# A change to a kernel

A Trainium2 kernel in raw Bass. Each change is traced through the code before it is run; then its result is given, and at the end why.

## The inputs

From the reference program:

~~~python
D_MODEL = 1024
BATCH = 1
SEQ = 256
DEPTH = 2
POOL_WIDTH = D_MODEL // 4
POOL_WINDOWS = (2, 4, 8, 16)
POOL_GROUPS = len(POOL_WINDOWS)
POOL_GROUP_DIM = POOL_WIDTH // POOL_GROUPS
CONV_WIDTH = D_MODEL // 4
CONV_K = 3
HEAD_DIM = 64
ATTN_HEADS = 8
ATTN_WIDTH = ATTN_HEADS * HEAD_DIM
ROPE_DIM = HEAD_DIM // 4
ROPE_THETA = 500000.0
MOBA_BLOCK = 256
MOBA_TOPK = 3
Q_CHUNK = 32
N_BRANCH = 3
IN_WIDTH = POOL_WIDTH + 3 * CONV_WIDTH + 3 * ATTN_WIDTH + N_BRANCH * D_MODEL
D_FF = -(-8 * D_MODEL // (3 * 256)) * 256
EPS = 1e-6
NEG = -1e30
POS_OFFSET_MAX = 1024
CHUNK = 64
Q_BLOCK = 128
MLA_HEADS = 8
DIFF_HEADS = 4
FOX_HEADS = 4
D_MIX = (MLA_HEADS + DIFF_HEADS + FOX_HEADS) * HEAD_DIM
MLA_Q_RANK = 384
MLA_KV_RANK = 256
MLA_NOPE = 64
MLA_ROPE = 32
MLA_V = HEAD_DIM
DIFF_QK = HEAD_DIM // 2
DIFF_V = HEAD_DIM
DIFF_ROT = DIFF_QK // 4
DIFF_W = DIFF_HEADS * HEAD_DIM
FOX_W = FOX_HEADS * HEAD_DIM
N_EXPERTS = 16
N_GROUPS = 4
GROUP_SIZE = N_EXPERTS // N_GROUPS
def setup_inputs(seed=0):
    out = dict(first_inputs(seed))
    for name, value in second_inputs(seed + 1).items():
        if name != "x":
            out[name + "_2"] = value
    return out
def setup_inputs(seed=0):
    import zlib
    import numpy as np
    out = dict(_drawn_inputs(seed))
    spreads = {}
    factors = {'q_norm_w': 4.896,
     'k_norm_w': 3.933,
     'mla_q_norm_g_2': 8.0,
     'mla_kv_norm_g_2': 6.269,
     'diff_lam_q1_2': 3.51,
     'diff_lam_k1_2': 6.007,
     'diff_subln_g_2': 2.831}
    for name, (base, spread) in spreads.items():
        noise = np.random.default_rng([zlib.crc32(name.encode()), seed]).standard_normal(out[name].shape)
        drawn = base * np.exp(spread * noise) if base else spread * noise
        out[name] = jnp.asarray(drawn.astype(out[name].dtype))
    for name, factor in factors.items():
        out[name] = (out[name] * factor).astype(out[name].dtype)
    return out
~~~

## The kernel

This version passes the check below. Parts that the changes do not touch are left out, as marked.

~~~python
from contextlib import ExitStack
import numpy as np
import concourse.bass as bass
from concourse import mybir
F32 = mybir.dt.float32
F32R = mybir.dt.float32r
I32 = mybir.dt.int32
ALU = mybir.AluOpType
ACT = mybir.ActivationFunctionType
AX = mybir.AxisListType
P = 128
T = 256
D = 1024
KD = D // P
NT = T // P
LAYERS = 2
COLS = 512
# ... lines 18 to 23 left out
ROT = 16
# ... lines 25 to 70 left out
IN2 = 2212
CQ, CKV, KR = 384, 256, 32
# ... lines 73 to 76 left out
NE, FE = 16, 512
ALPHA = (2 * LAYERS) ** 0.25
CAP = 64
# ... lines 80 to 91 left out
GROUP = 8
# ... lines 93 to 108 left out
    def __init__(self, sem, per, prime=0, per2=0):
        self.sem, self.per, self.prime, self.per2 = sem, per, prime, per2
    def at(self, l, k):
        return self.sem, l * self.per + (k + self.prime)
    def at2(self, l, k):
        return self.sem, l * self.per2 + (k + self.prime + LAYERS * self.per)
# ... lines 115 to 136 left out
def constants():
# ... lines 138 to 151 left out
    def rows(a):
        return np.ascontiguousarray(np.broadcast_to(a.reshape(-1), (P, a.size)))
    fold = (np.arange(P)[:, None] % 32 == np.arange(NE)[None, :]).astype(np.float32)
    return {"c_fold": fold, "c_ident": ident, "c_mask": mask, "c_mask2": mask2, "c_tri": tri, "c_count": count.reshape(P, 2 * T),
            "c_slot": rows(np.tile(np.arange(1, CAP + 1), 2).astype(np.float32)), "c_freq": rows(freq), "c_order": rows(order), "c_lam": rows(lam)}
def program(nc, A, out):
    with ExitStack() as top:
        def sb(name, shape, dt=F32, ctx=top):
            return ctx.enter_context(nc.sbuf_tensor(name, shape, dt))
        def sem(name):
            return top.enter_context(nc.semaphore(name))
        def counted(name, per, prime=0, per2=0):
            return Count(sem(name), per, prime, per2)
        gp = top.enter_context(nc.psum_tensor("gp", [P, 2, NT, COLS], F32))
        mp = top.enter_context(nc.psum_tensor("mp", [P, 4, COLS], F32))
        raw = sb("raw", [P, RAW, UNITS])
        halves = ExitStack()
        whi = sb("whi", [P, SPLIT, UNITS], F32R, ctx=halves)
        wlo = sb("wlo", [P, SPLIT, UNITS], F32R, ctx=halves)
        halves.close()
        raw_deep = sb("raw_deep", [P, 2 * SPLIT, UNITS])
        x = sb("x", [P, NT, D])
        turned = ExitStack()
        xt_hi = sb("xt_hi", [P, KD, T], F32R, ctx=turned)
        xt_lo = sb("xt_lo", [P, KD, T], F32R, ctx=turned)
        turned.close()
        xfs = ExitStack()
        xf = sb("xf", [P, KD, T], ctx=xfs)
        xfs.close()
        xg_first = sb("xg_first", [P, KD, GROUP * CAP])
# ... lines 182 to 199 left out
        one = ExitStack()
        acc = sb("acc", [P, 2, D], ctx=one)
        grow = sb("grow", [P, 2, D], ctx=one)
# ... lines 203 to 205 left out
        crows = sb("crows", [KD, P], ctx=one)
        cact = sb("cact", [P, KD], ctx=one)
        csig = sb("csig", [P, KD], ctx=one)
        qkw = sb("qkw", [P, LAYERS, 2, HD], ctx=one)
        poolw = sb("poolw", [P, LAYERS, 2, P], ctx=one)
        modc = sb("modc", [P, 6, KD], ctx=one)
        scol = sb("scol", [P, 2, KD], ctx=one)
        mix = ExitStack()
# ... lines 214 to 227 left out
        mix.close()
        ffn = ExitStack()
# ... lines 230 to 233 left out
        xn2 = sb("xn2", [P, NT, D], ctx=ffn)
        ffn.close()
        one.close()
        two = ExitStack()
        lnw = sb("lnw", [P, 2, D], ctx=two)
        mask2 = sb("mask2", [P, 3 * P], ctx=two)
        tri = sb("tri", [P, P], ctx=two)
        centred = ExitStack()
        cen = sb("cen", [P, NT, D], ctx=centred)
        centred.close()
        h_lo = sb("h_lo", [P, NT, D], F32R, ctx=two)
# ... lines 245 to 251 left out
        rw = sb("rw", [P, KD, 32], ctx=two)
# ... lines 253 to 255 left out
        cgc = sb("cgc", [P, CQ + CKV], ctx=two)
        subc = sb("subc", [P, HD], ctx=two)
        lamt = sb("lamt", [P, 2, DW], ctx=two)
        lame = sb("lame", [P, 2], ctx=two)
        nlam = sb("nlam", [P, 1], ctx=two)
# ... lines 261 to 267 stand in the diff
        rt1 = sb("rt1", [P, NT * MH * KR], ctx=latent)
        rt2 = sb("rt2", [P, NT * MH * KR], ctx=latent)
        latent.close()
        xg_second = sb("xg_second", [P, KD, GROUP * CAP], ctx=two)
# ... lines 272 to 282 left out
        gs = sb("gs", [P, 8], ctx=two)
        gr = sb("gr", [P, 8], ctx=two)
        den = sb("den", [P, NT], ctx=two)
        dg = sb("dg", [P, NT, NE], ctx=two)
# ... lines 287 to 292 stand in the diff
        km = sb("km", [P, NT, MH, MQ], ctx=heads)
        vm = sb("vm", [P, NT, MH, HD], ctx=heads)
        fq = sb("fq", [P, NT, FH, FW], ctx=heads)
        fk = sb("fk", [P, NT, FH, FW], ctx=heads)
        od = sb("od", [P, NT, DH * HD], ctx=heads)
        qkt = sb("qkt", [P, 2, 4 * P], ctx=heads)
        sc2 = sb("sc2", [P, 3, 3 * P], ctx=heads)
        pt2 = sb("pt2", [P, 3 * P], ctx=heads)
# ... lines 301 to 314 stand in the diff
        o = u[:, :, 0:COLS]
        stationary = {"xt": (xt_hi, xt_lo), "bt": (bt_hi, bt_lo), "at": (at_hi, at_lo)}
        landed = [counted(f"landed{i}", 16 * G_LAYER // RAW, 0, 16 * (S2_MOE // RAW + TURNS)) for i in range(RAW)]
        raw_read = [counted(f"raw_read{i}", G_LAYER // RAW, 1, S2_MOE // RAW + TURNS) for i in range(RAW)]
# ... lines 319 to 323 left out
        w_used = counted("w_used", S_LAYER, SPLIT, S2_LAYER)
# ... lines 325 to 340 left out
        tr_done = counted("tr_done", X_LAYER - 1, 0, X2_LAYER)
        ft_ready = counted("ft_ready", FT_LAYER)
        ft_hi = counted("ft_hi", X_LAYER, 0, X2_H)
# ... lines 344 to 399 left out
        silu2_done = counted("silu2_done", 0, 0, NE)
        ab2_ready = counted("ab2_ready", 0, 0, NE)
        ab2_turned = counted("ab2_turned", 0, 0, NE)
        abt_taken = counted("abt_taken", 0, 0, NE)
# ... lines 404 to 407 left out
        y_taken = counted("y_taken", 0, 0, 4)
# ... lines 409 to 413 left out
        pick_ready = counted("pick_ready", 0, 0, NT * NE // GROUP)
        gathered = counted("gathered", 0, 0, 2 * KD)
        xg_dve = counted("xg_dve", 0, 0, KD // 2 + KD)
        xg_act = counted("xg_act", 0, 0, KD // 2)
        hh_ready = counted("hh_ready", 0, 0, 2)
# ... lines 419 to 424 stand in the diff
        ag_ready = counted("ag_ready", 0, 0, NE)
        yx_ready = counted("yx_ready", 0, 0, NE)
        y_done = counted("y_done", 0, 0, 1)
        out_done = sem("out_done")
# ... lines 429 to 433 left out
        def weights(item, l):
            kind, n = item
            if kind == "ada":
                vec, i = divmod(n % (6 * ADA), ADA)
                return A["w_ada"][(l + 1) % LAYERS if n >= 6 * ADA else l, 2 * P * i:2 * P * (i + 1), D * vec:D * (vec + 1)], 2, D
# ... lines 439 to 442 left out
            if n < S_BR + 2:
                return A[("p_pool", "p_conv")[n - S_BR]][l, :, :], 2, D
# ... lines 445 to 455 left out
            return A["w_down"][l, P * first:P * (first + units), :], units, D
        def weights2(s, l):
            if s < S2_UQ:
                j, h = divmod(s, 2)
                wide = min(COLS, IN2 - COLS * j)
# ... lines 461 to 468 left out
        def expert_weights(l, e, i):
            if i < 4:
                rows = A["exp_w_gate_2" if i % 2 == 0 else "exp_w_up_2"][l, e, 4 * P * (i // 2):4 * P * (i // 2 + 1), :]
                return rows.rearrange("(k p j) n -> p k (j n)", p=P, j=2)
# ... lines 473 to 490 left out
        def early(n):
            part = raw[:, n] if n < RAW else raw_deep[:, n - RAW]
            return parts_of(part, 2, D)
# ... lines 494 to 499 left out
        def job_operands(j):
            if j < MH:
                return qm[:, :, j, :], km[:, :, j, :], vm[:, :, j, :], MQ ** -0.5, mask2
            if j < MH + 2 * DH:
                i = j - MH
                return (pr[:, :, C_DQ + DW * i:C_DQ + DW * (i + 1)], pr[:, :, C_DK + DW * i:C_DK + DW * (i + 1)],
                        pr[:, :, C_DV + HD * (i // 2):C_DV + HD * (i // 2 + 1)], DW ** -0.5, mask2)
            i = j - MH - 2 * DH
            return fq[:, :, i, :], fk[:, :, i, :], pr[:, :, C_FV + HD * i:C_FV + HD * (i + 1)], HD ** -0.5, mask
        MOD_BANK = (0, 1, 0, 2, 0, 2)
        bank_gu, bank_y, bank_tr, bank_xg = gp[:, 0, 0, :], gp[:, 0, 1, :], gp[:, 1, 0, :], gp[:, 1, 1, :]
        small = bank_tr
        first_banks = (bank_xg, bank_tr, bank_y, bank_gu, bank_xg, bank_tr, bank_y, bank_xg)
        assert NE == 2 * GROUP and KD == GROUP and GROUP * CAP == COLS
        abt = sg2
# ... lines 515 to 579 left out
        def _(pool):
# ... lines 581 to 593 left out
            for l in range(LAYERS):
                pool.wait_ge(*x_final.at(l, 0))
                for i, vec in enumerate((2, 5)):
                    pool.dma_start(grow[:, i, :],
                                   A["b_ada"][l, D * vec:D * (vec + 1)].partition_broadcast(P)).then_inc(grow_in.sem, 16)
# ... lines 599 to 631 left out
        def _(act):
            for l in range(LAYERS):
                rows = ((A["b_ada"][l], PC_BADA, 48), (A["norm1_w"][l], PC_N1, KD), (A["norm2_w"][l], PC_N2, KD),
# ... lines 635 to 640 left out
            act.activation(csig[:, :], mp[:, 2, 0:KD], ACT.Sigmoid).then_inc(csig_ready, 1)
            act.wait_ge(x_in, 16)
            for l in range(LAYERS):
                def split(s, l=l):
# ... lines 645 to 648 left out
                    act.activation(slot(whi, s % SPLIT, units, cols), slot(raw, g % RAW, units, cols),
                                   ACT.Copy).then_inc(hi_done.sem, 1)
                def high_plain(bank, f, dst):
                    act.wait_ge(*tr_done.at(l, f))
                    act.activation(dst, chunks(mp[:, bank, :]), ACT.Copy).then_inc(ft_hi.sem, 1)
                def high(f, dst):
                    act.wait_ge(*ft_ready.at(l, ft_index(f) + 1))
                    act.activation(dst, chunks(ft[:, f % 2, :]), ACT.Copy).then_inc(ft_hi.sem, 1)
# ... lines 657 to 659 left out
                def normalise(xn, i):
                    for t in range(NT):
                        act.activation(xn[:, t, :], x[:, t, :], ACT.Square, accum_out=ssq[:, t:t + 1]).then_inc(sq_done.sem, 1)
                    root(i, NT)
                    act.wait_ge(*rr_ready.at(l, i + 1))
                    for t in range(NT):
                        act.activation(xn[:, t, :], x[:, t, :], ACT.Copy, scale=rr[:, t:t + 1]).then_inc(xn_ready.sem, 1)
                def take_w_in(j):
                    act.wait_ge(*w_used.at(l, JOB_END[j] + 1))
                    if j < 5:
                        act.activation(u[:, 0, COLS * j:COLS * (j + 1)], gp[:, j % 2, 0, :], ACT.Copy).then_inc(pair_free[j % 2].sem, 1)
                    else:
                        act.activation(gl[:, :, COLS * (j - 5):COLS * (j - 4)], gp[:, j % 2, :, :], ACT.Copy).then_inc(pair_free[j % 2].sem, 2)
# ... lines 673 to 681 left out
                for s in range(10):
# ... lines 683 to 688 left out
                    if s == 5:
                        act.wait_ge(*pair_free[0].at(l, 2))
                        act.wait_ge(*pair_free[1].at(l, 2))
                        for t in range(NT):
                            act.activation(gl[:, t, 0:D], u[:, t, 0:D], ACT.Square).then_inc(sq_done.sem, 1)
                    if s == 6:
                        root(1, 2 * NT * HEADS)
                for i in range(12):
# ... lines 697 to 699 left out
                    if i == 0:
                        act.wait_ge(*qkt_done.at(l, 1))
                        for b in range(4):
                            dst = (qt, kt)[b // 2][:, 2 * (b % 2):2 * (b % 2) + 2, :]
                            act.activation(dst, chunks(mp[:, b, :]), ACT.Copy).then_inc(qkt_taken.sem, 1)
                    if i == 1:
                        act.wait_ge(*pct_done.at(l, 1))
                        for b, dst in enumerate((pp[:, :, PAD:PAD + T], zp[:, :, PAD:PAD + T], bg[:, :, :])):
                            act.activation(dst, chunks(mp[:, b, :]), ACT.Copy).then_inc(pct_taken.sem, 1)
                    h = i - 2
                    if 0 <= h < HEADS:
                        act.wait_ge(*s_max.at(l, h + 1))
                        for t, (a, b) in enumerate(((0, P), (P, 3 * P))):
                            act.activation(sc[:, h % 2, a:b], sc[:, h % 2, a:b], ACT.Exp, bias=nmax[:, h % 2, t:t + 1],
                                           accum_out=rsum[:, h % 2, t:t + 1]).then_inc(e_done.sem, 1)
                    h = i - 3
                    if 0 <= h < HEADS:
                        act.wait_ge(*pt_done.at(l, h + 1))
                        act.activation(pt[:, :], mp[:, 2, 0:3 * P], ACT.Copy).then_inc(pt_taken.sem, 1)
# ... lines 719 to 737 left out
                for s in range(S_FF, S_DOWN):
# ... lines 739 to 741 left out
                    if r == 2:
# ... lines 743 to 748 left out
                        act.activation(sg[:, :, 0:wide], gp[:, q % 2, :, 0:wide], ACT.Silu).then_inc(silu_done.sem, 1)
# ... lines 750 to 761 left out
            for l in range(LAYERS):
                def split(s, l=l):
# ... lines 764 to 767 left out
                    act.activation(slot(whi, s % SPLIT, units, cols), parts_of(part, units, cols),
                                   ACT.Copy).then_inc(hi_done.sem, 1)
                def high(bank, f, dst, n=2):
                    act.wait_ge(*tr_done.at2(l, f + 1))
                    act.activation(dst, mp[:, bank, 0:T * n].rearrange("p (k t) -> p k t", k=n), ACT.Copy).then_inc(ft_hi.sem, 1)
# ... lines 773 to 775 left out
                def take(q, dst):
                    act.wait_ge(*w_used.at2(l, job2_end(q) + 1))
                    act.activation(dst, gp[:, q % 2, 0, 0:dst.shape[-1]], ACT.Copy).then_inc(pair_free[q % 2].sem, 1)
# ... lines 779 to 783 left out
                for s in range(S2_UQ):
                    split(s + 2)
                    if s % 2:
                        j = s // 2
                        take(j, pr[:, 0, COLS * j:min(COLS * (j + 1), IN2)])
                    if s == 3:
                        act.wait_ge(*pair_free[0].at2(l, 2))
                        act.wait_ge(*pair_free[1].at2(l, 2))
                        for t in range(NT):
                            act.activation(rt1[:, 0:CQ], pr[:, t, 0:CQ], ACT.Square, accum_out=lsum4[:, t:t + 1]).then_inc(mla_sq.sem, 1)
                            act.activation(rt2[:, 0:CKV], pr[:, t, CQ:CQ + CKV], ACT.Square, accum_out=lsum4[:, 2 + t:3 + t]).then_inc(mla_sq.sem, 1)
# ... lines 795 to 812 left out
                for i in range(AJ + 4):
                    if i < AJ:
                        act.wait_ge(*t2_done.at2(l, i + 1))
                        w = job_width(i)
                        act.activation(qkt[0:w, i % 2, :], mp[0:w, 0, :], ACT.Copy).then_inc(t2_taken.sem, 1)
                    j = i - 2
                    if 0 <= j < AJ:
# ... lines 820 to 822 left out
                        for t, (a, b) in enumerate(((0, P), (P, 3 * P))):
                            act.activation(sc2[:, j % 3, a:b], sc2[:, j % 3, a:b], ACT.Exp, bias=nmax2[:, j % 3, t:t + 1],
                                           accum_out=rsum2[:, j % 3, t:t + 1]).then_inc(e2_done.sem, 1)
                    j = i - 3
                    if 0 <= j < AJ:
                        act.wait_ge(*p2_done.at2(l, j + 1))
                        act.activation(pt2[:, :], mp[:, 2, 0:3 * P], ACT.Copy).then_inc(p2_taken.sem, 1)
# ... lines 830 to 835 left out
                for b in (1, 3):
                    act.wait_ge(*tr_done.at2(l, X2_H + b + 1))
                    act.activation(xf[:, 2 * b:2 * b + 2, :], chunks(mp[:, b, :]), ACT.Copy).then_inc(xf_act.sem, 1)
                act.wait_ge(*h_ready.at2(l, 2))
                for t in range(NT):
                    act.activation(h_hi[:, t, :], x[:, t, :], ACT.Copy).then_inc(hh_ready.sem, 1)
                act.wait_ge(*logits_done.at2(l, 1))
                act.activation(rsc[:, :, :], small[:, 0:NT * NE].rearrange("p (t n) -> p t n", t=NT), ACT.Sigmoid).then_inc(rsc_ready.sem, 1)
                def last_use(e, i):
                    _, _, read, before = ring2(unit_at(e, i))
# ... lines 846 to 859 stand in the diff
                        act.activation(xg[0][:, c, :], first_banks[c], ACT.Copy).then_inc(xg_act.sem, 1)
                    silu_x(0)
                    for e in range(1, NE):
                        take_turned(e - 1)
                        silu_x(e)
                        result(e - 1)
                    take_turned(NE - 1)
                    result(NE - 1)
                    for c in (silu2_done, abt_taken):
                        act.sem_inc(c.sem, NE)
# ... lines 870 to 879 stand in the diff
                dense = act.value_load(dense_i[0:1, 0:1], min_val=0, max_val=1)
                with act.If(dense == 0):
                    gathered_experts()
                with act.Else():
# ... lines 884 to 892 left out
        def _(dve):
# ... lines 894 to 901 left out
            def ada(n, g, l, lk):
# ... lines 903 to 906 left out
                w, a = slot(raw, g % RAW, 2, D), acc[:, vec % 2, :]
# ... lines 908 to 923 left out
            def split2(s, l):
# ... lines 925 to 927 left out
                dve.tensor_tensor(slot(wlo, s % SPLIT, units, cols), parts_of(part, units, cols),
                                  slot(whi, s % SPLIT, units, cols).bitcast(F32), ALU.subtract).then_inc(read.sem, 1)
            for l in range(LAYERS):
                def lk(ins):
                    link(ins, l * CHAIN)
                def angles():
# ... lines 934 to 944 left out
                    lk(dve.tensor_scalar(angk[:, :, :, :], angk[:, :, :, :], nearest, None, ALU.subtract))
# ... lines 946 to 984 left out
                def split(s, l=l):
# ... lines 986 to 988 left out
                    dve.tensor_tensor(slot(wlo, s % SPLIT, units, cols), slot(raw, g % RAW, units, cols),
                                      slot(whi, s % SPLIT, units, cols).bitcast(F32), ALU.subtract).then_inc(raw_read[g % RAW].sem, 1)
# ... lines 991 to 996 left out
                def take_mod(vec, l=l):
# ... lines 998 to 1003 left out
                    else:
                        src = gp[:, 0, vec, 0:KD] if l == 0 and vec < 2 else mp[:, MOD_BANK[vec], 0:KD]
                        dve.tensor_tensor(modc[:, vec, :], src, pcol[:, l, KD * vec:KD * (vec + 1)], ALU.add).then_inc(mod_taken.sem, 1)
                def norm_columns(i, vec, l=l):
                    dve.wait_ge(*mod_taken.at(l, vec + 2))
                    at = (PC_N1, PC_N2)[i]
                    lk(dve.scalar_tensor_tensor(out=scol[:, i, :], in0=modc[:, vec + 1, :], scalar=1.0,
                                                in1=pcol[:, l, at:at + KD], op0=ALU.add, op1=ALU.mult))
# ... lines 1012 to 1018 left out
                def row_norm(i):
                    dve.wait_ge(*sq_done.at(l, 2 * i + 2))
                    dve.tensor_scalar(rv[:, 0:NT], ssq[:, :], 1.0 / D, EPS, ALU.mult, ALU.add).then_inc(rv_ready.sem, 1)
                    rsqrt(i, NT)
                def low(f, hi, lo):
                    dve.wait_ge(*ft_hi.at(l, f + 1))
                    dve.tensor_tensor(lo, chunks(ft[:, f % 2, :]), hi.bitcast(F32), ALU.subtract).then_inc(ft_lo.sem, 1)
# ... lines 1026 to 1030 left out
                def lows(f0, n, dst, c0, bank0=0):
                    hi, lo = dst
                    for b in range(n):
                        c = c0 + 2 * b
                        dve.wait_ge(*ft_hi.at(l, f0 + b + 1))
                        dve.tensor_tensor(lo[:, c:c + 2, :], chunks(mp[:, bank0 + b, :]), hi[:, c:c + 2, :].bitcast(F32),
                                          ALU.subtract).then_inc(ft_lo.sem, 1)
# ... lines 1038 to 1056 left out
                def take_w_in(j):
                    dve.wait_ge(*w_used.at(l, JOB_END[j] + 1))
                    dve.tensor_copy(u[:, 1, COLS * j:COLS * (j + 1)], gp[:, j % 2, 1, :]).then_inc(pair_free[j % 2].sem, 1)
                def qk_norm_rope(stage):
                    qk = u[:, :, 0:2 * COLS].rearrange("p t (h d) -> p t h d", d=HD)
                    n = 2 * NT * HEADS
                    half = ROT // 2
# ... lines 1064 to 1133 left out
                def merge(b, n):
# ... lines 1135 to 1139 left out
                    dve.tensor_tensor(m if b == 0 else gate, gp[:, q % 2, :, :], gate, ALU.mult).then_inc(pair_free[q % 2].sem, 2)
# ... lines 1141 to 1145 left out
                def residual(q, n, i, tmp):
                    dve.wait_ge(*w_used.at(l, JOB_END[q] + 1))
                    gb = grow[:, i, COLS * n:COLS * (n + 1)].unsqueeze(1).broadcast_to((P, NT, COLS))
                    dve.tensor_tensor(tmp, gp[:, q % 2, :, :], gb, ALU.mult).then_inc(pair_free[q % 2].sem, 2)
# ... lines 1150 to 1231 left out
                for s in range(S_FF, S_DOWN):
# ... lines 1233 to 1239 left out
                    if r == 3:
# ... lines 1241 to 1243 left out
                        dve.tensor_tensor(ab[:, :, 0:wide], gp[:, q % 2, :, 0:wide], sg[:, :, 0:wide], ALU.mult).then_inc(ab_ready.sem, 1)
# ... lines 1245 to 1273 left out
            def layer_norm(src, roots, rows, lk, paired=False):
# ... lines 1275 to 1283 left out
                dve.wait_ge(*rows)
# ... lines 1285 to 1305 left out
            for l in range(LAYERS):
                def lk(ins):
                    link(ins, l * CHAIN2 + (base2 + CHAIN2))
                def spread(f0, units, dst):
                    hi, lo = dst
                    for b, n in enumerate(units):
                        c = 2 * b
                        dve.wait_ge(*ft_hi.at2(l, f0 + (b + 1)))
                        dve.tensor_tensor(lo[:, c:c + n, :], mp[:, b, 0:T * n].rearrange("p (k t) -> p k t", k=n),
                                          hi[:, c:c + n, :].bitcast(F32), ALU.subtract).then_inc(ft_lo.sem, 1)
# ... lines 1316 to 1361 left out
                lk(dve.tensor_tensor(fz[:, :, :], pr[:, :, C_FF:C_FF + FH], fbc[:, :].unsqueeze(1).broadcast_to((P, NT, FH)), ALU.add))
# ... lines 1363 to 1366 left out
                lk(dve.tensor_tensor(nlam[:, :], lame[:, 1:2], lame[:, 0:1], ALU.subtract))
                lk(dve.tensor_tensor(nlam[:, :], nlam[:, :], lami[:, :], ALU.subtract))
                dve.wait_ge(*fl_ready.at2(l, 1))
                lk(dve.tensor_scalar(fz[:, :, :], fz[:, :, :], 0.0, None, ALU.min))
                dve.tensor_tensor(fz[:, :, :], fz[:, :, :], fl[:, :, :], ALU.subtract).then_inc(logf_ready.sem, 1)
                for s in range(S2_UQ, S2_OUT):
# ... lines 1373 to 1377 left out
                    else:
                        for t in range(NT):
                            kv = gp[:, q % 2, t, :].rearrange("p (h d) -> p h d", h=4)
# ... lines 1381 to 1386 left out
                kr = pr[:, :, C_KR:C_KR + KR].unsqueeze(2)
# ... lines 1388 to 1390 left out
                for c in (C_DQ, C_DK):
                    rotate(pr[:, :, c:c + 2 * DH * DW].rearrange("p t (h d) -> p t h d", d=DW)[:, :, :, 0:DROT], 2, 2 * DH, DROT)
                dve.sem_inc(diff_ready.sem, 1)
                up = HD ** 0.5
                for dst, c in ((fq, C_FQ), (fk, C_FK)):
                    lk(dve.tensor_copy(dst[:, :, :, 0:HD], pr[:, :, c:c + FH * HD].rearrange("p t (h d) -> p t h d", d=HD)))
# ... lines 1397 to 1402 left out
                for i in range(AJ + 4):
                    j = i - 1
                    if 0 <= j < AJ:
                        scale, m = job_operands(j)[3:]
# ... lines 1407 to 1409 left out
                        lk(dve.scalar_tensor_tensor(out=sc2[:, j % 3, :], in0=mp[:, 1, 0:3 * P], scalar=scale,
# ... lines 1411 to 1442 left out
                for s in range(S2_OUT, S2_MOE):
                    if s + 2 < S2_MOE:
                        split2(s + 2, l)
                    if s % 2 == (S2_OUT + 1) % 2:
# ... lines 1447 to 1450 left out
                        dve.scalar_tensor_tensor(out=xs, in0=xs, scalar=ALPHA, in1=gp[:, q % 2, :, :], op0=ALU.mult, op1=ALU.add).then_inc(x2_sum.sem, 1)
# ... lines 1452 to 1458 left out
                def beats(dst, v):
# ... lines 1460 to 1464 left out
                    lk(dve.tensor_tensor(e_, vj, vi, ALU.is_gt))
# ... lines 1466 to 1472 left out
                for t in range(NT):
                    dve.wait_ge(*hh_ready.at2(l, t + 1))
                    dve.tensor_tensor(h_lo[:, t, :], x[:, t, :], h_hi[:, t, :].bitcast(F32), ALU.subtract).then_inc(hl_ready.sem, 1)
# ... lines 1476 to 1493 left out
                lk(dve.tensor_scalar(many[:, :], many[:, :], float(CAP), None, ALU.is_gt))
# ... lines 1495 to 1497 left out
                def select(group):
                    if group:
                        dve.wait_ge(*gathered.at2(l, KD * group))
                    shape = (P, GROUP, CAP)
                    for t in range(NT):
                        dve.tensor_tensor(pick[:, t, :].rearrange("p (r n) -> p r n", r=GROUP),
                                          slots[:, 0:CAP].unsqueeze(1).broadcast_to(shape),
                                          key[:, t, GROUP * group:GROUP * (group + 1)].unsqueeze(2).broadcast_to(shape),
                                          ALU.is_equal).then_inc(pick_ready.sem, 1)
                select(0)
                def select_gates(e):
                    if e:
                        dve.wait_ge(*ax_turned.at2(l, e))
                    for t in range(NT):
                        ins = dve.tensor_scalar(place[:, t, :], slots[:, :], key[:, t, e:e + 1], dg[:, t, e:e + 1],
                                                ALU.is_equal, ALU.mult)
                    ins.then_inc(place_ready.sem, 1)
                def take_tokens(group, c, bank):
                    dve.wait_ge(*gathered.at2(l, KD * group + c + 1))
                    dve.tensor_copy(xg[group][:, c, :], bank).then_inc(xg_dve.sem, 1)
                def gate_up(e):
# ... lines 1519 to 1534 stand in the diff
                        for j in range(2):
                            ins = dve.scalar_tensor_tensor(out=by_pairs(cen[:, t, :], j), in0=in_pairs(x[:, t, :], j), scalar=ALPHA,
                                                           in1=by_pairs(y, j), op0=ALU.mult, op1=ALU.add)
                            ins.then_inc(y_taken.sem, 1)
                    dve.wait_ge(*y_taken.at2(l, 4))
# ... lines 1540 to 1544 left out
                def every_expert():
# ... lines 1546 to 1554 left out
                    with dve.Fori(0, NE) as e:
                        dve.wait_ge(*silu2_done.at2(l, e + 1))
                        for t in range(NT):
                            ins = dve.scalar_tensor_tensor(out=ab2[:, t, :], in0=gp[:, 1, t, :], scalar=dg[:, t, bass.ds(e, 1)],
                                                           in1=sg2[:, t, :], op0=ALU.mult, op1=ALU.mult)
# ... lines 1560 to 1562 left out
                        ins.then_inc(ab2_ready.sem, 1)
                        dve.wait_ge(*down_done.at2(l, e + 1))
                        for n in range(2):
                            ys = cen[:, :, COLS * n:COLS * (n + 1)]
# ... lines 1567 to 1573 stand in the diff
                dense = dve.value_load(dense_i[0:1, 0:1], min_val=0, max_val=1)
                with dve.If(dense == 0):
                    gathered_experts()
                with dve.Else():
# ... lines 1578 to 1583 left out
        def _(pe):
# ... lines 1585 to 1590 left out
            pe.transpose(mp[:, 2, 0:KD], crows[:, :], ident[0:KD, 0:KD]).then_inc(c_turned, 1)
# ... lines 1592 to 1594 left out
            def sum_mod(vec, l):
# ... lines 1596 to 1600 left out
                else:
                    bank = gp[:, 0, vec, :] if l == 0 and vec < 2 else mp[:, MOD_BANK[vec % 6], :]
                    for c in range(KD):
                        mm = pe.matmul(bank[:, c:c + 1], a[:, P * c:P * (c + 1)], ones[:, 0:1], start=True, stop=True)
                mm.then_inc(acc_read.sem, 1)
            for l in range(LAYERS):
                def product(s):
# ... lines 1608 to 1611 left out
                    for q, c0, wide, parts, first, last, name in group_jobs(s):
# ... lines 1613 to 1615 left out
                        for t in range(NT):
                            ts = slice(P * t, P * (t + 1))
                            for n, (unit, chunk) in enumerate(parts):
                                for m, (a, w) in enumerate(((a_hi, w_hi), (a_hi, w_lo), (a_lo, w_hi))):
                                    mm = pe.matmul(gp[:, q % 2, t, 0:wide], a[:, chunk, ts], w[:, unit, c0:c0 + wide],
# ... lines 1621 to 1647 left out
                def scores(h):
                    if h >= 2:
                        pe.wait_ge(*s_max.at(l, h - 1))
                    r, c = slice(HD * (h % 2), HD * (h % 2) + HD), h // 2
# ... lines 1652 to 1749 left out
            for l in range(LAYERS):
                def multiply(s, q, units, cols, chunk0, src, first, last):
# ... lines 1752 to 1757 left out
                    for t in range(NT):
                        ts = slice(P * t, P * (t + 1))
                        for unit in range(units):
                            for m, (a, w) in enumerate(((a_hi, w_hi), (a_hi, w_lo), (a_lo, w_hi))):
                                mm = pe.matmul(gp[:, q % 2, t, 0:cols], a[:, chunk0 + unit, ts], w[:, unit, :],
# ... lines 1763 to 1788 left out
                for b in range(3):
                    turn(b, pr, 2 * P * b, 2 if b < 2 else 1).then_inc(tr_done.sem, 1)
# ... lines 1791 to 1862 left out
                for c in range(KD):
# ... lines 1864 to 1878 left out
                def gather(group, c, bank):
                    if c == 0:
                        pe.wait_ge(*pick_ready.at2(l, NT * (group + 1)))
                    for t in range(NT):
                        for h in (h_hi, h_lo):
                            mm = pe.matmul(bank, h[:, t, P * c:P * (c + 1)], pick[:, t, :],
                                           start=t == 0 and h is h_hi, stop=t == 1 and h is h_lo)
                    mm.then_inc(gathered.sem, 1)
                def side_by_side(e, i, a, chunk0, column0, order, bank, first, last):
# ... lines 1888 to 1892 left out
                    for c in range(4):
                        for n, (w, read) in enumerate(units):
                            columns = slice(CAP * order[n], CAP * (order[n] + 1))
                            mm = pe.matmul(bank[columns, :], a[:, chunk0 + c, column0:column0 + CAP], w[:, c, :],
# ... lines 1897 to 1899 left out
                def gate_up(e, half):
                    side_by_side(e, 2 * half, xg[e // GROUP], 4 * half, CAP * (e % GROUP), (1, 0), bank_gu, half == 0, half == 1)
                def down(e):
                    pe.wait_ge(*ag_ready.at2(l, e + 1))
                    for i in range(4, 6):
                        part, there, read, before = ring2(unit_at(e, i))
                        pe.wait_ge(*there.at2(l, 16 * (before + 1)))
                        w = parts_of(part, 2, D)
                        for c in range(2):
                            chunk = 2 * (i - 4) + c
                            for n in range(2):
                                mm = pe.matmul(bank_y[CAP * n:CAP * (n + 1), :], ag[:, CAP * chunk:CAP * (chunk + 1)], w[:, c, COLS * n:COLS * (n + 1)],
                                               start=chunk == 0, stop=chunk == 3)
                        mm.then_inc(read.sem, 1)
                def turn_gathered(e):
                    pe.wait_ge(*ax_ready.at2(l, e + 1))
                    pe.wait_ge(*place_ready.at2(l, e + 1))
                    for t in range(NT):
                        pe.transpose(bank_tr[:, T + P * t:T + P * (t + 1)], place[:, t, :], ident[:, :])
                    for c in range(4):
# ... lines 1920 to 1931 stand in the diff
                        pe.wait_ge(*xg_act.at2(l, 2 * half + 2))
                        pe.wait_ge(*xg_dve.at2(l, 2 * half + 2))
                    if e == GROUP:
                        pe.wait_ge(*xg_dve.at2(l, 4 * half + 8))
                def next_group(e):
                    if e < KD:
                        pe.wait_ge(*xg_dve.at2(l, KD // 2 + e))
                        gather(1, e, bank_xg)
                def gathered_experts():
                    pe.wait_ge(*hl_ready.at2(l, NT))
                    for c in range(KD):
                        if c >= 4:
                            before = first_banks[:c].index(first_banks[c]) if c < 7 else 4
                            taken = xg_act if before % 2 else xg_dve
                            pe.wait_ge(*taken.at2(l, before // 2 + 1))
                        gather(0, c, first_banks[c])
                    for half in range(2):
                        tokens_ready(0, half)
                        gate_up(0, half)
                    next_group(0)
                    for e in range(1, NE):
                        tokens_ready(e, 0)
                        pe.wait_ge(*ax_ready.at2(l, e))
# ... lines 1955 to 1968 left out
                def every_expert():
                    for e in range(NE):
                        pe.wait_ge(*y_added.at2(l, e + 1))
                        for i in range(6):
                            if i == 4:
                                pe.wait_ge(*ab2_ready.at2(l, e + 1))
                                for k in range(4):
                                    for t in range(NT):
                                        mm = pe.transpose(mp[:, k // 2, T * (k % 2) + P * t:T * (k % 2) + P * (t + 1)], ab2[:, t, P * k:P * (k + 1)], ident[:, :])
                                mm.then_inc(ab2_turned.sem, 1)
                                pe.wait_ge(*abt_taken.at2(l, e + 1))
                            part, there, read, before = ring2(unit_at(e, i))
                            pe.wait_ge(*there.at2(l, 16 * (before + 1)))
                            if i < 4:
                                w = parts_of(part, 4, COLS)
                                for t in range(NT):
                                    for c in range(4):
                                        mm = pe.matmul(gp[:, i % 2, t, :], xf[:, 4 * (i // 2) + c, P * t:P * (t + 1)], w[:, c, :],
                                                       start=c == 0 and i < 2, stop=c == 3 and i >= 2)
                            else:
                                w = parts_of(part, 2, D)
                                for t in range(NT):
                                    for c in range(2):
                                        for n in range(2):
                                            mm = pe.matmul(gp[:, n, t, :], abt[:, i - 4, T * c + P * t:T * c + P * (t + 1)], w[:, c, COLS * n:COLS * (n + 1)],
# ... lines 1994 to 2001 left out
                    for c, n in ((gathered, 2 * KD), (ax_turned, NE), (y_done, 1)):
# ... lines 2003 to 2015 left out
def kernel(**inputs):
# ... lines 2017 to 2024 left out
    for name, a in arrays.items():
        A[name.removeprefix("in_")] = nc.dram_tensor(name, a.shape, mybir.dt.from_np(a.dtype), kind="ExternalInput").ap()
    out = nc.dram_tensor("out_0", (1, T, D), F32, kind="ExternalOutput").ap()
    program(nc, A, out)
    return run_bass_kernel_spmd(nc, [arrays], core_ids=[0]).results[0]["out_0"]
~~~

## The check

Each version is built for the chip and then run in the instruction-level simulator with its race detector on. The run must end, and the outputs must be finite and agree with the reference within bounds. A version can fail by a data race, a semaphore race, a deadlock, NaN or inf, wrong values, a read of memory that it has not written, or a refusal by the build. The simulator fills memory that was never written with NaN and refuses most reads of bytes that still belong to an earlier tile. The race detector takes semaphore waits and drains, with what follows from them, as order. Queue order serves between TensorE's matmuls and transposes, except in the row-tile case below; on another engine it does not order a compute instruction's write after an earlier compute instruction's read, whatever the distance. It also counts as data races, when nothing orders them, two engines on one PSUM bank and 32-partition quadrant, reads included; two matmuls from different row tiles of one tiling mode into one bank and quadrant; and two Pool instructions in which different Q7 cores both read or both write the same 16 partitions, the cores being counted from each operand's start partition. A wait on an engine's compute instruction covers its earlier compute instructions. Most reads of SBUF or PSUM bytes last written under another tensor's name are refused, padding included.

## Change 1, to the kernel above

~~~diff
--- before.py
+++ after.py
@@ -261,7 +261,22 @@
         lamq = sb("lamq", [P, 4, DW], ctx=two)
         lami = sb("lami", [P, 1], ctx=two)
         fbc = sb("fbc", [P, FH], ctx=two)
-        pr = sb("pr", [P, NT, IN2], ctx=two)
+        mixed = ExitStack()
+        pr = sb("pr", [P, NT, IN2], ctx=mixed)
+        mixed.close()
+        every = ExitStack()
+        sg2 = sb("sg2", [P, NT, COLS], ctx=every)
+        ab2 = sb("ab2", [P, NT, COLS], ctx=every)
+        every.close()
+        yx_hi = sb("yx_hi", [P, COLS], F32R, ctx=two)
+        yx_lo = sb("yx_lo", [P, COLS], F32R, ctx=two)
+        back = sb("back", [P, T], F32R, ctx=two)
+        pick = sb("pick", [P, NT, GROUP * CAP], F32R, ctx=two)
+        ag = sb("ag", [P, 4 * CAP], ctx=two)
+        gx = sb("gx", [CAP, COLS], ctx=two)
+        ax = sb("ax", [CAP, COLS], ctx=two)
+        place = sb("place", [P, NT, 2 * CAP], ctx=two)
+        back_gates = sb("back_gates", [P, NT * IN2 - 7 * COLS - NT * GROUP * CAP // 2], ctx=two)
         latent = ExitStack()
         mt_hi = sb("mt_hi", [P, 6, T], F32R, ctx=latent)
         mt_lo = sb("mt_lo", [P, 6, T], F32R, ctx=latent)
@@ -287,6 +302,7 @@
         slots = sb("slots", [P, 2 * CAP], ctx=two)
         key = sb("key", [P, NT, NE], ctx=two)
         many = sb("many", [P, 1], ctx=two)
+        gate_of = sb("gate_of", [P, 1], ctx=two)
         dense_i = sb("dense_i", [P, 1], I32, ctx=two)
         heads = ExitStack()
         qm = sb("qm", [P, NT, MH, MQ], ctx=heads)
@@ -301,14 +317,8 @@
         heads.close()
         raw_more = sb("raw_more", [P, RAW, UNITS], ctx=two)
         h_hi = sb("h_hi", [P, NT, D], F32R, ctx=two)
-        pick = sb("pick", [P, NT, GROUP * CAP], F32R, ctx=two)
         two.close()
-        sg2, ab2 = pr[:, :, 0:COLS], pr[:, :, COLS:2 * COLS]
-        ag, yx = pr[:, 0, COLS:COLS + 4 * CAP], pr[:, 0, D:D + COLS]
-        gx, ax = pr[0:CAP, 1, 0:COLS], pr[0:CAP, 1, COLS:D]
-        place = pr[:, :, D + COLS:D + COLS + 2 * CAP]
         xg = (xg_first, xg_second)
-        back = cgc[:, 0:T]
         oa = cen
         xn1 = gl[:, :, 0:D]
         merged = u[:, :, 3 * COLS:5 * COLS]
@@ -419,6 +429,8 @@
         hl_ready = counted("hl_ready", 0, 0, 2)
         silux = counted("silux", 0, 0, NE)
         ax_ready = counted("ax_ready", 0, 0, NE)
+        yl_ready = counted("yl_ready", 0, 0, NE)
+        gate_ready = counted("gate_ready", 0, 0, NE)
         place_ready = counted("place_ready", 0, 0, NE)
         ax_turned = counted("ax_turned", 0, 0, NE)
         back_ready = counted("back_ready", 0, 0, NE)
@@ -846,14 +858,15 @@
                     return read.at2(l, before + 1)
                 def take_turned(e):
                     act.wait_ge(*ax_turned.at2(l, e + 1))
-                    act.activation(back, bank_tr[:, T:2 * T], ACT.Copy).then_inc(back_ready.sem, 1)
-                    act.activation(ag, bank_tr[:, 0:T], ACT.Copy).then_inc(ag_ready.sem, 1)
+                    act.activation(ag[:, :], bank_tr[:, 0:T], ACT.Copy).then_inc(ag_ready.sem, 1)
+                    act.activation(back_gates[:, 0:T], bank_tr[:, T:2 * T], ACT.Copy, accum_out=gate_of[:, :]).then_inc(gate_ready.sem, 1)
                 def silu_x(e):
                     act.wait_ge(*last_use(e, 3))
-                    act.activation(gx, bank_gu[CAP:2 * CAP, :], ACT.Silu).then_inc(silux.sem, 1)
+                    act.activation(gx[:, :], bank_gu[CAP:2 * CAP, :], ACT.Silu).then_inc(silux.sem, 1)
                 def result(e):
                     act.wait_ge(*last_use(e, 5))
-                    act.activation(yx, bank_y, ACT.Copy).then_inc(yx_ready.sem, 1)
+                    act.wait_ge(*gate_ready.at2(l, e + 1))
+                    act.activation(yx_hi[:, :], bank_y, ACT.Copy, scale=gate_of[:, :]).then_inc(yx_ready.sem, 1)
                 def gathered_experts():
                     for c in range(1, KD, 2):
                         act.wait_ge(*gathered.at2(l, c + 1))
@@ -870,10 +883,10 @@
                 def every_expert():
                     with act.Fori(0, NE) as e:
                         act.wait_ge(*gu_done.at2(l, e + 1))
-                        act.activation(sg2, gp[:, 0, :, :], ACT.Silu).then_inc(silu2_done.sem, 1)
+                        act.activation(sg2[:, :, :], gp[:, 0, :, :], ACT.Silu).then_inc(silu2_done.sem, 1)
                         act.wait_ge(*ab2_turned.at2(l, e + 1))
-                        act.activation(abt, mp[:, 0:2, :], ACT.Copy).then_inc(abt_taken.sem, 1)
-                    for c, n in ((silux, NE), (back_ready, NE), (ag_ready, NE), (yx_ready, NE), (xg_act, KD // 2)):
+                        act.activation(abt[:, :, :], mp[:, 0:2, :], ACT.Copy).then_inc(abt_taken.sem, 1)
+                    for c, n in ((silux, NE), (gate_ready, NE), (ag_ready, NE), (yx_ready, NE), (xg_act, KD // 2)):
                         act.sem_inc(c.sem, n)
                 act.wait_ge(*flag_ready.at2(l, 1))
                 act.sem_inc(loads, 1)
@@ -1519,16 +1532,29 @@
                     _, _, read, before = ring2(unit_at(e, 3))
                     dve.wait_ge(*read.at2(l, before + 1))
                     dve.wait_ge(*silux.at2(l, e + 1))
-                    dve.tensor_tensor(ax, gx, bank_gu[0:CAP, :], ALU.mult).then_inc(ax_ready.sem, 1)
+                    dve.tensor_tensor(ax[:, :], gx[:, :], bank_gu[0:CAP, :], ALU.mult).then_inc(ax_ready.sem, 1)
+                def way_back(e):
+                    dve.wait_ge(*ax_turned.at2(l, e + 1))
+                    dve.tensor_scalar(back[:, :], bank_tr[:, T:2 * T], 0.0, None, ALU.is_gt).then_inc(back_ready.sem, 1)
+                def low_result(e):
+                    dve.wait_ge(*yx_ready.at2(l, e + 1))
+                    dve.scalar_tensor_tensor(out=yx_lo[:, :], in0=bank_y, scalar=gate_of[:, :], in1=yx_hi[:, :].bitcast(F32),
+                                             op0=ALU.mult, op1=ALU.subtract).then_inc(yl_ready.sem, 1)
                 def gathered_experts():
                     for c in range(0, KD, 2):
                         take_tokens(0, c, first_banks[c])
                     select(1)
                     for e in range(NE):
+                        if e:
+                            way_back(e - 1)
                         select_gates(e)
                         gate_up(e)
                         if e < KD:
                             take_tokens(1, e, bank_xg)
+                        if e:
+                            low_result(e - 1)
+                    way_back(NE - 1)
+                    low_result(NE - 1)
                     dve.wait_ge(*y_done.at2(l, 1))
                     for t in range(NT):
                         y = mp[:, 2 * t:2 * t + 2, :].rearrange("p a n -> p (a n)")
@@ -1567,7 +1593,7 @@
                             dve.tensor_tensor(ys, ys, gp[:, n, :, :], ALU.add).then_inc(y_halves.sem, 1)
                         dve.wait_ge(*y_halves.at2(l, e * 2 + 2))
                         dve.sem_inc(y_added.sem, 1)
-                    for c, n in ((pick_ready, NT * (NE // GROUP - 1)), (xg_dve, KD // 2 + KD), (ax_ready, NE), (place_ready, NE), (y_taken, 4)):
+                    for c, n in ((pick_ready, NT * (NE // GROUP - 1)), (xg_dve, KD // 2 + KD), (ax_ready, NE), (place_ready, NE), (back_ready, NE), (yl_ready, NE), (y_taken, 4)):
                         dve.sem_inc(c.sem, n)
                 dve.wait_ge(*flag_ready.at2(l, 1))
                 dve.sem_inc(loads, 1)
@@ -1920,12 +1946,14 @@
                         mm = pe.transpose(bank_tr[:, CAP * c:CAP * (c + 1)], ax[:, P * c:P * (c + 1)], ident[0:CAP, 0:CAP])
                     mm.then_inc(ax_turned.sem, 1)
                 def scatter(e):
-                    pe.wait_ge(*yx_ready.at2(l, e + 1))
                     pe.wait_ge(*back_ready.at2(l, e + 1))
+                    pe.wait_ge(*yl_ready.at2(l, e + 1))
                     for t in range(NT):
-                        for half in range(2):
-                            rows = slice(CAP * half, CAP * (half + 1))
-                            mm = pe.matmul(mp[:, 2 * t + half, :], back[rows, P * t:P * (t + 1)], yx[rows, :], start=e == 0, stop=e == NE - 1)
+                        for y in (yx_hi, yx_lo):
+                            for half in range(2):
+                                rows = slice(CAP * half, CAP * (half + 1))
+                                mm = pe.matmul(mp[:, 2 * t + half, :], back[rows, P * t:P * (t + 1)], y[rows, :],
+                                               start=e == 0 and y is yx_hi, stop=e == NE - 1 and y is yx_lo)
                     return mm
                 def tokens_ready(e, half):
                     if e == 0:
~~~

### Trace

1. Hunks, in order.
   - SBUF: `pr` moves into its own `mixed` stack, closed at once. `sg2`, `ab2` follow in `every`, also closed. Then `yx_hi`, `yx_lo`, `back`, `pick`, `ag`, `gx`, `ax`, `place`, `back_gates` open in `two`, ahead of `latent`.
   - `gate_of` [P,1] is new. `pick` leaves the end, and the old views into `pr` and `cgc` go.
   - Semaphores `yl_ready` and `gate_ready` are new, NE each.
   - ACT: `take_turned` writes `ag`, then `back_gates` and `gate_of`. `result` scales `bank_y` into `yx_hi`. The dense branch's balance list swaps `back_ready` for `gate_ready`.
   - DVE: `way_back` reads `bank_tr` into `back`; `low_result` reads `bank_y` into `yx_lo`. The dense branch's list gains `back_ready` and `yl_ready`.
   - PE: `scatter` waits on `back_ready` and `yl_ready` and multiplies both halves of y.

2. How does allocation behave after a close? `whi` and `wlo` are closed and `raw_deep`, `2 * SPLIT` units, follows. `xt_hi` plus `xt_lo` is 2*8*256 = 4096 words, and `xg_first` is 8*512 = 4096 words. This is a stack whose closed space is handed to the next tensors. So `yx_hi` starts at the base of `pr`, and the new group lies on the bytes of `pr`.

3. Does the group cover `pr` exactly? `pr` is 2*2212 = 4424 words per partition. The group, in words:
   - `yx_hi` 512, `yx_lo` 512 (1024)
   - `back` 256 (1280)
   - `pick` 2*8*64 = 1024 (2304)
   - `ag` 4*64 = 256 (2560)
   - `gx` 512, `ax` 512 (3584); both have 64 partitions but reserve the bytes on all 128
   - `place` 2*128 = 256 (3840)
   - `back_gates` 4424 - 7*512 - 2*8*64//2 = 4424 - 3584 - 512 = 328 (4168)

   The total is 4168 words, 256 words (1024 bytes) short of 4424. The filler would have to be 584 words to reach the end. All sizes are multiples of 32 bytes, so padding does not make up the difference. The next allocation is `mt_hi = sb("mt_hi", [P, 6, T], F32R, ctx=latent)`. It therefore starts at word 4168 of `pr`, and its chunk 0 (256 words) is exactly the last 256 words of `pr`.

4. Which words of `pr` are those? 4168 - 2212 = 1956, so token tile 1, columns 1956 to 2211. `take(j, pr[:, 0, COLS*j:min(COLS*(j+1), IN2)])` fills tile 0 for j = 0..4 on ACT. Tile 1's counterpart is in unseen lines, but `pr` is read for both tiles. The `C_` constants are not printed. The widths 384+256+32 + 3*256 + 3*256 + 4 make 2212, so every column belongs to some operand; the first 640 are the latents (`pr[:, t, 0:CQ]`, `CQ:CQ + CKV`). The tail therefore holds later operands, in the natural order most of the `C_FV` columns and the four at `C_FF`.

5. Are both alive at once? PE turns `pr` with `for b in range(3): turn(b, pr, 2 * P * b, ...)`. ACT's `high` and DVE's `spread` then turn bank b into a hi and lo pair. The pair sized for the latents is `mt_hi`, `mt_lo` (6 chunks), feeding the jobs of S2_UQ to S2_OUT; the calls are left out, but nothing else printed in `latent` fits. After those jobs DVE still reads `pr`: `rotate(pr[:, :, c:c + 2 * DH * DW]...)` and `lk(dve.tensor_copy(dst[:, :, :, 0:HD], pr[:, :, c:c + FH * HD]...))`. PE later reads `pr[:, :, C_FV + HD * i:...]` or `pr[:, :, C_DV...]` as the values of the attention jobs. Whichever of these owns columns 1956 to 2211, its last writer is then `mt_hi` if the chunk was written after the projection was taken. If the chunk came before, the projection overwrote chunk 0 and the up projection reads bytes of `pr` under the name `mt_hi`. Either order gives a read of bytes last written under another name, which the check refuses. This happens before any expert code.

6. Could a race come first there? The fz line reads `pr[:, :, C_FF:C_FF + FH]` on DVE, while the `mt_hi` chunk is written by ACT. If `spread` is called before that line, its `dve.wait_ge(*ft_hi...)` orders the ACT write ahead and the read is a plain stale one. If not, the two are unordered. The lines between are left out, so the form at that point is not settled; the stale read of the values by PE remains either way.

7. `way_back(e)` waits only for `ax_turned` e+1 and reads `bank_tr[:, T:2 * T]` on DVE. `take_turned(e)` waits for the same count and reads `bank_tr[:, 0:T]`, then `bank_tr[:, T:2 * T]`, on ACT. For e=0, DVE enters iteration 1 and passes the same wait as ACT. No wait on `gate_ready` or `ag_ready` stands in `way_back`, and ACT has none on `back_ready`. The Trainium skill's PSUM page makes ScalarE-read with VectorE-read on one bank and quadrant a collision. The same holds for every e up to 15. This is a second fault, a bank conflict, certain on the gathered path.

8. `bank_y` is read by ACT in `result`, then by DVE in `low_result` after `yx_ready`, which orders the pair. `gate_of` is written before `gate_ready`; ACT waits on it itself, and DVE is covered through `yx_ready`. Its overwrite by `take_turned(e)` against `low_result(e-1)` depends on where PE places `scatter`, in lines left out.

9. Arithmetic: each slot's row of the turned `place` holds one gate among zeros, so the accumulator gives the gate and `is_gt` 0 gives the 0/1 map; an empty row gives 0. The start flag goes to `yx_hi` at e = 0 and the stop flag to `yx_lo` at e = 15, per bank. Operands in `scatter` are float32r on both sides. The dense branch adds NE to each new counter, so the totals agree.

10. Weighing: two faults. The 256-word shortfall puts `mt_hi` chunk 0 on the tail of `pr`, and both are needed in the second block's mixer, which in each layer runs before the experts. The unordered PSUM reads of `bank_tr` come later, in the expert loop. The first is met earlier and should show as a refused read of another tensor's bytes. A race is the alternative, either at the overlap itself or at `bank_tr`.

Verdict before the run: it reads memory that it has not written, or goes out of bounds (chance of passing: 3 in 100).

### Result

The version failed with a data race.

~~~text
RaceCondition: Single-core race (core 0)
WRITE(mt_hi) without proper synchronization with prior op WRITE(pr) which is DVE instruction #664, but this WRITE is only synchronized with DVE instructions through #663.
Prior Instruction I-4204 : DVE TensorCopy wait:S[w_used]>=143 out=[dt.float32@pr_set+3748:[[4424, 128], [1, 512]]] in=[dt.float32@gp_set+1536:[[2048, 128], [1, 512]]]  update:S[pair_free1]++1
Current Instruction I-1843 : ACT Activation wait:S[tr_done]>=57 out=[dt.float32r@mt_hi_set:[[1536, 128], [1, 512]]] in=[dt.float32@mp_set:[[2048, 128], [1, 512]], 0, 1, 0] func=ActivationFunctionType.Copy  update:S[ft_hi]++1
~~~

## Trying a fix

Steps 3 to 6 found it: ACT `I-1843` writes `mt_hi` at `tr_done`>=57, unordered with DVE `I-4204` filling `pr` from word 3748, across 4168. `back_gates` must reach 4424, with 584 words. Step 7's concurrent `bank_tr` reads need `gate_ready` before `way_back`.

~~~diff
--- before.py
+++ after.py
@@ -277,5 +277,5 @@
         ax = sb("ax", [CAP, COLS], ctx=two)
         place = sb("place", [P, NT, 2 * CAP], ctx=two)
-        back_gates = sb("back_gates", [P, NT * IN2 - 7 * COLS - NT * GROUP * CAP // 2], ctx=two)
+        back_gates = sb("back_gates", [P, NT * IN2 - 7 * COLS - T], ctx=two)
         latent = ExitStack()
         mt_hi = sb("mt_hi", [P, 6, T], F32R, ctx=latent)
@@ -1535,4 +1535,5 @@
                     dve.tensor_tensor(ax[:, :], gx[:, :], bank_gu[0:CAP, :], ALU.mult).then_inc(ax_ready.sem, 1)
                 def way_back(e):
+                    dve.wait_ge(*gate_ready.at2(l, e + 1))
                     dve.wait_ge(*ax_turned.at2(l, e + 1))
                     dve.tensor_scalar(back[:, :], bank_tr[:, T:2 * T], 0.0, None, ALU.is_gt).then_inc(back_ready.sem, 1)
~~~

The group now ends at word 4424, so `mt_hi` starts past `pr`; the extra 1024 bytes are less than the old end copy of `pick` took. `gate_ready` puts both ACT reads of `bank_tr` before the DVE read, and `place_ready` carries that to the next transposes. The main risk is a deadlock if the left-out lines place `scatter(e - 1)` before `next_group(e)`, since `low_result(e - 1)` follows `take_tokens(1, e, bank_xg)`. The fix probably passes. Chance of passing: 77 in 100.

The patched version passed the check.

The run confirms that `mt_hi` clear of `pr` removes the reported race; the patched version was not run on a chip. The length cures the fault and keeps the whole change. The `gate_ready` wait was not tested alone, so step 7's fault is not proven by a run; it makes the `ax_turned` wait in `way_back` redundant. The try says that steps 3 to 6 found the cause, but they found only the overlap: the pair of unordered writes comes from the message.

## Why change 1 failed

The rule that decides is the race detector's: two writes to the same bytes on different engines must be ordered by waits or drains, or by what follows from them. Sharing a closed tensor's space brings no order. Before the change `pr` was held in `two`, so `mt_hi` lay after it and no wait was needed. A chip could be harmed too (not run): the Trainium skill's page "Trainium Architecture — The Big Picture" calls unsynced concurrent access to one memory a real hazard. Of the two writes in the message, the later to land would destroy the other's data in columns 1956 to 2047.

The trace in hindsight. Steps 3 and 4 recount correctly and name the shortfall, down to the 584 words needed. Step 5 stopped short: "Either order gives a read of bytes last written under another name" holds only if the two writes are ordered. The step assumed some order between them and looked only at later reads. Step 6 tested a race on the `C_FF` read alone, never the two writes. Its claim that the stale read of the values "remains either way" also takes `mt_hi` to be the last writer, which nothing orders and which step 5 had left open. Step 10 then ranked the refused read first.

The printed code pointed to the race. ACT's `take` for j = 3 needs `w_used` at `job2_end(q) + 1` (DVE's copy of tile 1 is not printed, but the message shows it waiting on `w_used` too), while the squares at `if s == 3:` wait only for `pair_free` 2 and PE's `turn` loop covers 640 columns. Nothing printed makes `high` into `mt_hi` wait for DVE's late copies.

Step 7's second fault, DVE and ACT both reading `bank_tr` after `ax_turned`, agrees with the PSUM page but was not what stopped this run.

To carry over. When a filler tensor is sized so that new tensors cover a closed one, add up the group in words against it; if the next tensor falls inside, check every pair of accesses to the shared bytes of which at least one is a write, two writes included, for an order between them. Order alone is not enough: neither tensor may write those bytes while the other's data in them is still needed.
